# A change to a kernel

A Trainium2 kernel in raw Bass. Each change is traced through the code before it is run; then its result is given, and at the end why.

## The inputs

From the reference program:

~~~python
D_MODEL = 1024
BATCH = 1
SEQ = 512
DEPTH = 2
GRID_W = 64
CTX_LEN = 256
HEAD_DIM = 64
NORM_EPS = 1e-6
NA_HEADS = 8
NA_WIN_ROWS = 8
NA_WIN_COLS = 16
NA_W = NA_HEADS * HEAD_DIM
SW_HEADS = 8
SW_KV_HEADS = 2
SW_WINDOW = 128
SW_BLOCK = 128
SW_QW = SW_HEADS * HEAD_DIM
SW_KVW = SW_KV_HEADS * HEAD_DIM
ROPE_THETA = 10000.0
ROPE_FREQS = HEAD_DIM // 4
CONV_WIDTH = 512
CONV_K = 3
D_FF = -(-8 * D_MODEL // (3 * 256)) * 256
N_BRANCHES = 3
IN_SPLITS = (NA_W, NA_W, NA_W, SW_QW, SW_KVW, SW_KVW, CONV_WIDTH, CONV_WIDTH, CONV_WIDTH, N_BRANCHES * D_MODEL)
N_IN = sum(IN_SPLITS)
kernel_name = "hybrid_dit_natten_swa_shortconv"
_drawn_inputs = setup_inputs
def setup_inputs(seed: int = 0) -> dict:
    key = jax.random.key(seed)
    ks = jax.random.split(key, 20)
    f32 = jnp.float32
    def nrm(k, shape, scale):
        return jax.random.normal(k, shape, f32) * scale
    return {
        "x": nrm(ks[0], (BATCH, SEQ, D_MODEL), 1.0),
        "c": nrm(ks[1], (BATCH, D_MODEL), 1.0),
        "ctx": nrm(ks[2], (BATCH, CTX_LEN, D_MODEL), 1.0),
        "c_ctx": nrm(ks[3], (D_MODEL,), 1.0),
        "w_ada": nrm(ks[4], (DEPTH, D_MODEL, 6 * D_MODEL), 0.5 * D_MODEL ** -0.5),
        "b_ada": nrm(ks[5], (DEPTH, 6 * D_MODEL), 0.02),
        "norm1_g": 1.0 + nrm(ks[6], (DEPTH, D_MODEL), 0.02),
        "norm2_g": 1.0 + nrm(ks[7], (DEPTH, D_MODEL), 0.02),
        "w_in": nrm(ks[8], (DEPTH, D_MODEL, N_IN), D_MODEL ** -0.5),
        "b_gate": nrm(ks[9], (DEPTH, N_BRANCHES * D_MODEL), 0.02),
        "na_rpb": nrm(ks[10], (DEPTH, NA_HEADS, 2 * NA_WIN_ROWS - 1, 2 * NA_WIN_COLS - 1), 0.1),
        "sw_sink": nrm(ks[11], (DEPTH, SW_HEADS), 1.0),
        "conv_w": nrm(ks[12], (DEPTH, CONV_K, CONV_WIDTH), CONV_K ** -0.5),
        "w_br_a": nrm(ks[13], (DEPTH, NA_W, D_MODEL), NA_W ** -0.5),
        "w_br_b": nrm(ks[14], (DEPTH, SW_QW, D_MODEL), SW_QW ** -0.5),
        "w_br_c": nrm(ks[15], (DEPTH, CONV_WIDTH, D_MODEL), CONV_WIDTH ** -0.5),
        "w_o": nrm(ks[16], (DEPTH, D_MODEL, D_MODEL), D_MODEL ** -0.5),
        "w_ffn_up": nrm(ks[17], (DEPTH, D_MODEL, 2 * D_FF), D_MODEL ** -0.5),
        "w_ffn_down": nrm(ks[18], (DEPTH, D_FF, D_MODEL), D_FF ** -0.5),
        "final_norm_g": 1.0 + nrm(ks[19], (D_MODEL,), 0.02),
    }
def setup_inputs(seed=0):
    import zlib
    import numpy as np
    out = dict(_drawn_inputs(seed))
    spreads = {}
    factors = {'norm1_g': 5.477,
     'norm2_g': 26.578,
     'b_gate': 8.0,
     'na_rpb': 64.0,
     'sw_sink': 8.0,
     'final_norm_g': 7.929}
    for name, (base, spread) in spreads.items():
        noise = np.random.default_rng([zlib.crc32(name.encode()), seed]).standard_normal(out[name].shape)
        drawn = base * np.exp(spread * noise) if base else spread * noise
        out[name] = __import__('jax').numpy.asarray(drawn.astype(out[name].dtype))
    for name, factor in factors.items():
        out[name] = (out[name] * factor).astype(out[name].dtype)
    return out
~~~

## The kernel

This version passes the check below. Parts that the changes do not touch are left out, as marked.

~~~python
from contextlib import ExitStack
import concourse.bass as bass
from concourse import mybir
F32 = mybir.dt.float32
F32R = mybir.dt.float32r
ALU = mybir.AluOpType
ACT = mybir.ActivationFunctionType
AX = mybir.AxisListType
P = 128
D_MODEL = 1024
KC = D_MODEL // P
SEQ = 512
CTX = 256
TALL = SEQ + CTX
DEPTH = 2
GRID_W = 64
ROWS = SEQ // GRID_W
HD = 64
NA_HEADS = 8
WIN_ROWS, WIN_COLS = 8, 16
RPB = (2 * WIN_ROWS - 1) * (2 * WIN_COLS - 1)
RPB_W = 2 * WIN_COLS - 1
SW_HEADS = 8
PAIRS = 4
# ... lines 25 to 32 left out
QSCALE = HD ** -0.5
RPB_PAD = 8
SEG = (WIN_ROWS - 1) * RPB_W + 32
CT_QA, CT_KA, CT_VA, CT_QB, CT_KB, CT_VB, CT_X, CT_GB, CT_GC, CT_ZG = 0, 4, 8, 12, 16, 17, 18, 22, 26, 30
V_BADA, V_N1, V_N2, V_BGATE, V_CONV, V_FINAL, V_C, V_CC, V_END = 0, 48, 56, 64, 88, 100, 108, 116, 124
SH1, SC1, G1, SH2, SC2, G2 = range(6)
BAND0, BAND_END, CTX_END, SINK = 128, 512, 768, 768
class Stage:
    def __init__(self, name, layer, trips, blocks, ada, counts):
        self.name, self.layer, self.trips = name, layer, trips
# ... lines 43 to 45 left out
        self.per = len(blocks)
        self.ada = ada
        self.counts = counts
        self.base = {}
    def pos(self, tag):
        return self.tags.index(tag)
# ... lines 52 to 55 left out
    tiles = []
# ... lines 57 to 67 left out
    _, _, width, band, _ = tile
    cols = [(v, BAND_END - width - BAND0 + P * n) for n, v in enumerate(band)]
    cols += [(4, BAND_END - BAND0), (5, BAND_END - BAND0 + P)]
    return [cols[n:n + 2] for n in range(0, len(cols), 2)]
def plan():
    stages = []
    def add(name, layer, trips, blocks=(), ada=None, **counts):
        if ada:
            counts.update(ada_rows_copied=ada[2], ada_cols_done=ada[2], ada_cols_added=ada[2])
        stages.append(Stage(name, layer, trips, list(blocks), ada, counts))
# ... lines 78 to 81 left out
    for l in range(DEPTH):
        nt = len(attention_tiles("A", l))
        ga = sum(len(chunk_groups(t)) for t in attention_tiles("A", l))
# ... lines 85 to 101 stand in the diff
            y_step=3, c_done=1, c_hi=1, c_lo=1)
        add("mergeC", l, 8, with_ada(merge) if ahead else merge, (l + 1, 0, 1) if ahead else None,
# ... lines 104 to 117 left out
    for st in stages:
        st.block = block
        block += st.trips * st.per
        st.base = dict(totals)
# ... lines 122 to 124 left out
def build(nc, x, c, ctx, c_ctx, w_ada, b_ada, norm1_g, norm2_g, w_in, b_gate, rpb, sw_sink, conv_w,
          w_br_a, w_br_b, w_br_c, w_o, w_up, w_down, final_g, ident_in, masks_a, masks_b, rope_in, comb_in,
          out):
    stage_of, stages, totals = plan()
# ... lines 129 to 131 left out
    for st, i, k in blocks:
# ... lines 133 to 135 left out
    for b, (st, i, k) in enumerate(blocks):
# ... lines 137 to 140 left out
    with stack:
        def sb(where, name, shape, dt=F32):
            return where.enter_context(nc.sbuf_tensor(name, shape, dt))
        def sem(name):
            return stack.enter_context(nc.semaphore(name))
        x_t = sb(stack, "x_t", [P, KC, TALL])
        h_hi = sb(stack, "h_hi", [P, KC, TALL], F32R)
        h_lo = sb(stack, "h_lo", [P, KC, TALL], F32R)
# ... lines 149 to 151 left out
        ident = sb(stack, "ident", [P, P])
# ... lines 153 to 175 left out
        with ExitStack() as r:
# ... lines 177 to 185 stand in the diff
                q_lo = sb(r2, "q_lo_t", [P, TALL], F32R)
                k_hi = sb(r2, "k_hi_t", [P, 640 + CTX], F32R)
                k_lo = sb(r2, "k_lo_t", [P, 640 + CTX], F32R)
                v_hi = sb(r2, "v_hi_t", [P, TALL], F32R)
# ... lines 190 to 193 left out
                    probs = sb(r3, "probs", [P, 2, 2, 644])
# ... lines 195 to 199 left out
                    v_fm = sb(r3, "v_fm", [P, TALL])
# ... lines 201 to 216 left out
        with ExitStack() as r:
            r.enter_context(nc.sbuf_tensor("under_y", [P, 3 * TALL], F32))
            y_fm = sb(r, "y_fm", [P, KC, SEQ])
            y_tok = sb(r, "y_tok", [P, 2, D_MODEL])
        psum = stack.enter_context(nc.psum_tensor("psum", [P, 8 * 512], F32))
        def bank(n, width=512):
            return psum[:, 512 * n:512 * n + width]
# ... lines 224 to 235 left out
        s_ms = sem("mean_square_step")
# ... lines 237 to 241 left out
        s_rpb = sem("rpb_loaded")
# ... lines 243 to 247 left out
        WI = w_in.rearrange("l (kc p) (ct f) -> l ct p kc f", p=P, f=P)
# ... lines 249 to 256 left out
        def block_source(st, i, k):
            l, name = st.layer, st.name
            slot = w_raw[:, st.slots[k], :]
            def cols(kc):
                return slot[:, 0:kc * P].rearrange("p (kc f) -> p kc f", f=P)
            tag = st.tags[k]
            if st.ada and tag[0] == "a":
                al, first, n = st.ada
# ... lines 265 to 272 stand in the diff
                d = cols(KC // 2)
                first = KC // 2 * int(tag[1])
# ... lines 275 to 298 left out
        def block_at(st, i, k):
            if isinstance(i, int):
                b = st.block + i * st.per + k
                if b >= len(blocks):
                    return None
                return (*blocks[b], b)
            assert k < 2 * st.per
            return (st, i + k // st.per, k % st.per, i * st.per + (st.block + k))
# ... lines 307 to 313 left out
        def passes(eng, st, body, first=0):
            for i in range(first):
                body(i)
            if st.trips > first + 1:
                with eng.Fori(first, st.trips - 1) as i:
                    body(i)
            body(st.trips - 1)
        def at(st, name, i, k):
            return i * st.counts[name] + (st.base.get(name, 0) + k)
        def wait(eng, st, name, i, k=None):
            v = at(st, name, i, st.counts[name] if k is None else k)
            if not (isinstance(v, int) and v <= 0):
                eng.wait_ge(s[name], v)
        def wait_block(eng, st, i, k):
            eng.wait_ge(s_block, block_at(st, i, k)[3] + 1)
        def wait_lo(eng, b):
            if isinstance(b, int) and b < by_vector:
                eng.wait_ge(s_wlov, b + 1)
            else:
                eng.wait_ge(s_wlo, b + 1)
        def slot_distance(blk):
            st, i, k, b = blk
# ... lines 336 to 341 stand in the diff
        def wait_total(eng, st, name):
            v = st.base.get(name, 0)
            if v > 0:
                eng.wait_ge(s[name], v)
        def segs(width):
            return [(0, 0, SEQ)] + ([(1, SEQ, TALL)] if width == TALL else [])
        def width_of(l):
            return TALL if l == 0 else SEQ
        def perm(ap):
            return ap.rearrange("p (r c) -> p c r", c=GRID_W)
        def grid(ap):
            return ap.rearrange("p (c r) -> p c r", r=ROWS)
        def chunk(t, i, k, n=2):
            if isinstance(i, int):
                return t[:, n * i + k, :]
            return t[:, :, :].rearrange("p (c k) t -> p c k t", k=n)[:, i, k, :]
        def x_chunk(i, k, n):
            return chunk(x_t, i, k, n)
        def tile_of(t, i):
            return t[:, i, :]
        pair = tile_of
        def ada_col(l, e, piece, i, k):
# ... lines 364 to 370 left out
        def sink_col(l, e, i):
            return sink[:, l, 4 * e:4 * e + 4].rearrange("p (a b) -> p a b", b=1)[:, i, :]
# ... lines 373 to 396 stand in the diff
                    pieces.append((perm(d[:, 0:SEQ])[:, c0:c0 + P // ROWS, :], grid(src)))
                else:
                    pieces.append((d[:, q0:q0 + P], src))
            return pieces
        block = stack.enter_context(nc.Block())
        @block.sync
        def _(sp):
# ... lines 404 to 425 left out
            def load(blk):
# ... lines 427 to 430 left out
                if not (isinstance(last, int) and last < 0):
                    sp.wait_ge(s_whi, last + 1)
                    wait_lo(sp, last)
                for dst, src in block_source(st, i, k):
                    sp.dma_start(dst, src).then_inc(s_load[st.slots[k]], 16)
            first = stage_of["ada", 0]
# ... lines 437 to 445 stand in the diff
                        sp.dma_start(rpb_back[:, h, :], src).then_inc(s_rpb, 16)
                def body(i, st=st):
                    for k in range(st.per):
                        load(block_at(st, i, k + 2))
                if st.per:
                    passes(sp, st, body)
            for t in range(SEQ // P):
                sp.wait_ge(s_ytok, t + 1)
                sp.dma_start(out[0, t * P:(t + 1) * P, :], y_tok[:, t % 2, :]).then_inc(s_out[t % 2], 16)
            for n in range(2):
                sp.wait_ge(s_out[n], 16 * (SEQ // P // 2))
        @block.gpsimd
        def _(pool):
# ... lines 459 to 486 left out
            for st in stages:
                if st.name == "out" or (st.name == "down1"):
                    number += 1
                    if st.name == "out":
                        wait(pool, stage_of["split", st.layer], "h_lo_done", 3)
                    else:
                        wait(pool, stage_of["up1", st.layer], "act_lo", HALF_FF - 1)
                    new_sum(number)
# ... lines 495 to 505 stand in the diff
                        ins.then_inc(s["bias_done"], 1)
                    for k in range(st.per):
# ... lines 508 to 524 stand in the diff
                b = block_at(st, i, k)[3]
# ... lines 526 to 540 left out
            def project(*args, **kw):
                for _ in steps(*args, **kw):
                    pass
            def together(*parts):
                for _ in zip(*parts):
                    pass
                for part in parts:
                    for _ in part:
                        pass
# ... lines 550 to 596 left out
            def stage_norm(st, width, number):
# ... lines 598 to 601 left out
                pe.wait_ge(s["sq_added"], sums[before, (number - 1) // 2 if number == 1 else (number - 2) // 2])
# ... lines 603 to 620 stand in the diff
                        for m, (q, kk) in enumerate(((q_hi, k_hi), (q_hi, k_lo), (q_lo, k_hi))):
                            if width:
                                pe.matmul(psum[:, base + BAND_END - width:base + BAND_END],
                                          q[rows_, q0:q0 + P], kk[rows_, k0:k0 + width],
                                          start=m == 0, stop=m == 2)
# ... lines 626 to 638 stand in the diff
                        if gg >= 2:
# ... lines 640 to 657 stand in the diff
                        if g == len(groups) - 1:
                            ins.then_inc(s["o_done"], 1)
                    turn(0)
# ... lines 661 to 679 stand in the diff
                wait(pe, merge, "mix_done", 7)
                if merge.ada:
                    wait(pe, merge, "ada_cols_added", 7)
            def stage_bkv(st):
# ... lines 684 to 690 stand in the diff
                width = width_of(st.layer)
                def body(i):
                    wait(pe, st, "o_lo", i, 0)
                    project(st, i, 0, 0, h_hi, h_lo, 4, width, last=False)
                    project(st, i, 1, 0, h_hi, h_lo, 4, width, first=False, kc0=4)
                    attention(st, "B", i)
                passes(pe, st, body)
# ... lines 698 to 709 stand in the diff
                    wait(pe, st, "gate_ready", i, 0)
                    project(st, i, st.pos("z"), 0, h_hi, h_lo, KC, width)
# ... lines 712 to 721 left out
                def body(i):
                    wait(pe, st, "c_done", i, 0)
                    for k in range(3):
                        project(st, i, k, 2 * k, h_hi, h_lo, KC, width)
# ... lines 726 to 730 left out
                def body(i):
                    for k in range(2):
                        wait(pe, st, "x_updated", i, k - 1)
                        project(st, i, k, 2 * k, h_hi, h_lo, KC, width,
                                ready=ready if isinstance(i, int) and i == 0 and k == 0 else None)
# ... lines 736 to 772 left out
            for l in range(DEPTH):
# ... lines 774 to 780 stand in the diff
                stage_merge(stage_of["mergeB", l])
                stage_c(stage_of["C", l])
# ... lines 783 to 798 left out
        def _(act):
# ... lines 800 to 810 left out
            def copy(dst, src, scale=1.0):
                return act.activation(dst, src, ACT.Identity, scale=scale)
            warmed = [0]
            def warm(function):
                n = warmed[0]
                warmed[0] += 1
                act.activation(warm_sb[:, n:n + 1], ones[:, 0:1], function)
# ... lines 818 to 852 left out
            def stage_norm(st, width, number, shift):
                root(width, number)
                def body(i):
                    for k in range(2):
                        wait(act, st, "normed", i, k + 1)
                        for e, t0, t1 in segs(width):
                            ins = act.activation(chunk(h_hi, i, k)[:, t0:t1], normed_t[:, k, t0:t1], ACT.Identity,
                                                 bias=ada_col(st.layer, e, shift, i, k))
                        ins.then_inc(s["h_hi_done"], 1)
                passes(act, st, body)
            def qk_hi(pieces, name, scale):
# ... lines 864 to 873 stand in the diff
                        return
# ... lines 875 to 884 stand in the diff
                    groups = chunk_groups(tile)
# ... lines 886 to 892 stand in the diff
                        turned(1)
                    exps(n + 1, 1)
                    if len(groups) > 2:
                        turned(2)
                    g0 += len(groups)
                    wait(act, st, "o_done", i, n + 1)
# ... lines 899 to 921 stand in the diff
# ... lines 922 to 925 left out
            def stage_bkv(st):
# ... lines 927 to 929 left out
                swap_halves(st, 0, bank(2))
                wait(act, st, "rope_step", 0)
# ... lines 932 to 942 stand in the diff
                    split_hi(block_at(st, i, 2))
# ... lines 944 to 988 left out
                def body(i):
                    for k in range(2):
                        copy(chunk(h_hi, i, k)[:, 0:width], chunk(merged, i, k)[:, 0:width])\
                            .then_inc(s["h_hi_done"], 1)
# ... lines 993 to 1003 left out
            def stage_up(st):
                width = width_of(st.layer)
                warm(ACT.Silu)
                def body(i):
# ... lines 1008 to 1010 left out
                    act.activation(silu_sb[:, 0:width], psum[:, 0:width], ACT.Silu).then_inc(s["silu_done"], 1)
                    split_hi(block_at(st, i, 3))
                    wait(act, st, "act_done", i)
                    copy(tile_of(a_hi, i)[:, 0:width], act_sb[:, 0:width]).then_inc(s["act_hi"], 1)
# ... lines 1015 to 1022 stand in the diff
                stage_merge(stage_of["mergeB", l])
                stage_c(stage_of["C", l])
# ... lines 1025 to 1038 left out
        def _(dve):
            prime(dve, "ada_cols_added", "masked", "o_lo", "mix_done", "mixed", "u_done", "c_done", "x_updated",
                  "act_done", "h_lo_done", "c_lo", "act_lo")
            def rest(dst, src, hi, scale=1.0):
                return dve.scalar_tensor_tensor(dst, src, scale, hi.bitcast(F32), ALU.mult, ALU.subtract)
# ... lines 1044 to 1091 left out
            def stage_norm(st, width, number, which, shift):
                modulation(st, which, (SC1, SC2)[which], (V_N1, V_N2)[which], number)
                inverse(width, number)
                def body(i):
# ... lines 1096 to 1102 left out
                    for k in range(2):
# ... lines 1104 to 1109 left out
                        ins.then_inc(s["h_lo_done"], 1)
                passes(dve, st, body)
            def qk_lo(st, i, his, pieces, name, scale):
                wait(dve, st, name + "_hi", i)
# ... lines 1114 to 1130 stand in the diff
                           .then_inc(s["sunk"], 1)
                        wait(dve, st, "sunk", i, e + 1)
                    if width:
                        if kind == "A":
# ... lines 1135 to 1143 left out
                        dve.tensor_tensor(at_, at_, by, ALU.add).then_inc(s["masked"], 1)
# ... lines 1145 to 1148 left out
                def normalise(n):
# ... lines 1150 to 1152 left out
                    for e in range(2):
                        wait(dve, st, "inv_done", i, 2 * n + e + 1)
                        c0 = BAND_END - tiles[n][2] - BAND0
                        part = probs[:, n % 2, e, c0:CTX_END - BAND0]
                        dve.tensor_scalar(part, part, rinv[:, n % 2, e:e + 1], None, ALU.mult)\
                           .then_inc(s["p_done"], 1)
                if kind == "A":
# ... lines 1160 to 1173 stand in the diff
                    for g in range(1, len(groups)):
                        turned(g)
                    g0 += len(groups)
                    wait(dve, st, "o_hi", i, n + 1)
                    for (dst, src), (hi, _) in zip(out_pieces(br_lo, kind, i, n, tile[0]),
# ... lines 1179 to 1191 stand in the diff
                dve.tensor_tensor(rc[:], src, rope[:, 0, :], ALU.mult).then_inc(s["rope_step"], 1)
                dve.tensor_tensor(rs[:], swap[:], rope[:, 1, :], ALU.mult).then_inc(s["rope_step"], 1)
                wait(dve, st, "rope_step", i, 2)
                dve.tensor_tensor(rc[:], rc[:], rs[:], ALU.add).then_inc(s["rope_step"], 1)
                wait(dve, st, "rope_step", i, 3)
            def stage_bkv(st):
# ... lines 1198 to 1204 stand in the diff
                    rotate(st, i, bank(0))
                    qk_lo(st, i, [(q_hi[:, a:b], None) for a, b in parts],
                          [(q_lo[:, a:b], rc[:] if a == 0 else bank(1, CTX)) for a, b in parts], "q", QSCALE)
                    attention(st, "B", i)
# ... lines 1209 to 1265 left out
                def body(i):
                    for k in range(2):
                        wait(dve, st, "h_hi_done", i, k + 1)
                        rest(chunk(h_lo, i, k)[:, 0:width], chunk(merged, i, k)[:, 0:width],
                             chunk(h_hi, i, k)[:, 0:width]).then_inc(s["h_lo_done"], 1)
# ... lines 1271 to 1284 left out
            def stage_up(st):
# ... lines 1286 to 1295 left out
                passes(dve, st, body)
# ... lines 1297 to 1303 stand in the diff
                stage_merge(stage_of["mergeB", l])
# ... lines 1305 to 1321 left out
    ident = np.eye(P, dtype=np.float32)
# ... lines 1323 to 1338 left out
def kernel(**inputs):
# ... lines 1340 to 1344 left out
    def give(name, a):
        a = np.ascontiguousarray(a)
        arrays[f"in_{name}"] = a
        args.append(nc.dram_tensor(f"in_{name}", a.shape, mybir.dt.from_np(a.dtype), kind="ExternalInput").ap())
# ... lines 1349 to 1360 left out
~~~

## The check

Each version is built for the chip and then run in the instruction-level simulator with its race detector on. The run must end, and the outputs must be finite and agree with the reference within bounds. A version can fail by a data race, a semaphore race, a deadlock, NaN or inf, wrong values, a read of memory that it has not written, or a refusal by the build. The simulator fills memory that was never written with NaN and refuses most reads of bytes that still belong to an earlier tile. The race detector takes semaphore waits and drains, with what follows from them, as order. Queue order serves between TensorE's matmuls and transposes, except in the row-tile case below; on another engine it does not order a compute instruction's write after an earlier compute instruction's read, whatever the distance. It also counts as data races, when nothing orders them, two engines on one PSUM bank and 32-partition quadrant, reads included; two matmuls from different row tiles of one tiling mode into one bank and quadrant; and two Pool instructions in which different Q7 cores both read or both write the same 16 partitions, the cores being counted from each operand's start partition. A wait on an engine's compute instruction covers its earlier compute instructions. Most reads of SBUF or PSUM bytes last written under another tensor's name are refused, padding included.

## Change 1, to the kernel above

~~~diff
--- before.py
+++ after.py
@@ -85,17 +85,21 @@
         gb = sum(len(chunk_groups(t)) for t in attention_tiles("B", l))
         now, ahead = l == 0, l + 1 < DEPTH
         add("norm1", l, 4, normed=2, h_hi_done=2, h_lo_done=2)
-        att = dict(q_hi=1, q_lo=1, scores_done=2 * nt, max_done=2 * nt, exp_done=2 * nt,
+        att = dict(scores_done=2 * nt, max_done=2 * nt, exp_done=2 * nt,
                    masked=8, inv_done=2 * nt, p_done=2 * nt, o_done=nt, o_hi=nt, o_lo=nt)
-        add("A", l, PAIRS, [("q", 2), ("k", 0), ("v", 1)], k_hi=1, k_lo=1, v_copied=1, vt_done=1,
-            v_hi=1, v_lo=1, bias_done=1, pt_done=ga, pt_hi=ga, pt_lo=ga, **att)
+        qkv = [("q", 2), ("k", 0), ("v", 1)]
+        made = dict(q_hi=1, q_lo=1, k_hi=1, k_lo=1, v_copied=1)
+        used = dict(vt_done=1, v_hi=1, v_lo=1, bias_done=1, pt_done=ga, pt_hi=ga, pt_lo=ga, **att)
+        add("A0", l, 1, qkv, **made)
+        add("A", l, PAIRS - 1, qkv, **made, **used)
+        add("Az", l, 1, **used)
         merge = [("z", 0), ("m", 1)]
         add("mergeA", l, 8, with_ada(merge) if now else merge, (l, ADA_FIRST, 1) if now else None,
             gate_ready=1, mix_done=1)
         add("Bkv", l, 1, [("k", 0), ("v", 1)], k_hi=1, k_lo=1, v_copied=1, vt_done=1, v_hi=1,
             v_lo=1, swapped=1, rope_step=3)
         add("B", l, PAIRS, [("q0", 0), ("q1", 1)], pt_done=gb, pt_hi=gb, pt_lo=gb, swapped=1, rope_step=3,
-            sunk=2, **att)
+            sunk=2, q_hi=1, q_lo=1, **att)
         add("mergeB", l, 8, with_ada(merge) if now else merge, (l, ADA_FIRST + 8, 1) if now else None,
             gate_ready=1, mix_done=1, mixed=1)
         add("C", l, 4, [("x", 2), ("c", 0), ("b", 1)], cx_copied=1, u_done=1,
@@ -177,9 +181,12 @@
             br_hi = sb(r, "br_hi", [P, PAIRS, TALL], F32R)
             br_lo = sb(r, "br_lo", [P, PAIRS, TALL], F32R)
             with ExitStack() as r2:
-                rpb_back = sb(r2, "rpb_back", [P, NA_HEADS, SEG])
-                rpb_seg = sb(r2, "rpb_seg", [P, NA_HEADS, 256])
-                bias = sb(r2, "bias", [P, 3, 2, 2 * P])
+                rpb_seg = sb(r2, "rpb_seg", [P, NA_HEADS, SEG])
+                v_fm_a = sb(r2, "v_fm_a", [P, TALL])
+                with ExitStack() as r3:
+                    rpb_back = sb(r3, "rpb_back", [P, NA_HEADS, SEG])
+                with ExitStack() as r3:
+                    bias = sb(r3, "bias", [P, 3, 2, 2 * P])
             merged = sb(r, "merged", [P, KC, TALL])
             with ExitStack() as r2:
                 q_hi = sb(r2, "q_hi_t", [P, TALL], F32R)
@@ -265,8 +272,8 @@
                 unit, half = int(tag[1:]) // 2, int(tag[1:]) % 2
                 return [(slot.rearrange("p (kc f) -> p kc f", f=ADA_W),
                          WADA[al, i * n + (first + unit), :, 4 * half:4 * half + 4])]
-            if name == "A":
-                return [(cols(KC), WI[l, i + dict(q=CT_QA, k=CT_KA, v=CT_VA)[tag]])]
+            if name in ("A0", "A"):
+                return [(cols(KC), WI[l, i + dict(q=CT_QA, k=CT_KA, v=CT_VA)[tag] + (1 if name == "A" else 0)])]
             if name == "Bkv":
                 return [(cols(KC), WI[l, dict(k=CT_KB, v=CT_VB)[tag]])]
             if name == "B":
@@ -336,6 +343,11 @@
             return distance[b] if isinstance(b, int) else distance[st.block + st.per + k]
         def h_ready(st):
             return lambda eng, kc: wait(eng, st, "h_lo_done", kc // 2, kc % 2 + 1)
+        def wait_before(eng, st, name, i):
+            if name in st.counts:
+                wait(eng, st, name, i, 0)
+            else:
+                wait_total(eng, st, name)
         def prime(eng, *names):
             for name in names:
                 eng.sem_inc(s[name], PRIMED[name])
@@ -373,24 +385,28 @@
         def rpb_runs(i, e):
             seg = rpb_seg[:, :, :].rearrange("p (i e) w -> p i e w", e=2)[:, i, e, :]
             return bass.AP(seg.tensor, seg.offset, [list(seg.ap[0]), [1, 32], [RPB_W, ROWS]])
-        def q_pieces_a(dst, width):
-            out_ = [(grid(dst[:, 0:SEQ]), perm(bank(0)))]
-            return out_ + ([(dst[:, SEQ:TALL], bank(1, CTX))] if width == TALL else [])
+        def score_base(kind, e):
+            return 768 + 512 * e if kind == "A" else 1024 * (1 + e)
+        def turn_bank(kind, g):
+            return (6, 4 if kind == "A" else 0)[g % 2]
+        def out_bank(kind, n):
+            return (7, 5 if kind == "A" else 1)[n % 2]
+        def q_pieces_a(dst, width, b):
+            out_ = [(grid(dst[:, 0:SEQ]), perm(bank(b)))]
+            return out_ + ([(dst[:, SEQ:TALL], bank(b + 1, CTX))] if width == TALL else [])
         def k_pieces_a(dst):
             src = perm(bank(2))
             return [(grid(dst[:, 64:64 + SEQ]), src), (grid(dst[:, 0:64]), src[:, 56:64, :]),
                     (grid(dst[:, 576:640]), src[:, 0:8, :]), (dst[:, 640:640 + CTX], bank(3, CTX))]
-        def v_pieces(kind):
-            if kind == "B":
-                return [(v_fm[:, :], psum[:, 2048:2048 + TALL])]
-            src = perm(bank(4))
-            return [(grid(v_fm[:, 64:SEQ]), src[:, 0:56, :]), (grid(v_fm[:, 0:64]), src[:, 56:64, :]),
-                    (v_fm[:, SEQ:TALL], bank(5, CTX))]
+        def v_pieces_a():
+            src = perm(bank(0))
+            return [(grid(v_fm_a[:, 64:SEQ]), src[:, 0:56, :]), (grid(v_fm_a[:, 0:64]), src[:, 56:64, :]),
+                    (v_fm_a[:, SEQ:TALL], bank(1, CTX))]
         def out_pieces(dst, kind, i, n, q0):
             pieces = []
             for e in range(2):
                 part = slice(HD * e, HD * e + HD)
-                src = bank((7, 1)[n % 2])[part, P * e:P * e + P]
+                src = bank(out_bank(kind, n))[part, P * e:P * e + P]
                 d = dst[part, i, :]
                 if kind == "A" and q0 < SEQ:
                     c0 = q0 // ROWS
@@ -437,9 +453,9 @@
             load(block_at(first, 0, 0))
             load(block_at(first, 0, 1))
             for st in stages:
-                if st.name == "A":
+                if st.name == "A0":
                     wait_total(sp, st, "masked")
-                    wait(sp, stage_of["norm1", st.layer], "h_lo_done", 3)
+                    wait(sp, stage_of["norm1", st.layer], "h_lo_done", 0, 1)
                     for h in range(NA_HEADS):
                         off = RPB_PAD + (st.layer * NA_HEADS + h) * RPB - 8
                         src = bass.AP(rpb.tensor, off, [[1, P // ROWS], [RPB_W, ROWS], [1, SEG]])
@@ -495,11 +511,12 @@
                 if st.name == "load":
                     add_squares(st, 0, 8)
                 def body(i, st=st):
-                    if st.name == "A":
+                    if st.name in ("A", "Az"):
+                        pair_ = i if st.name == "A" else PAIRS - 1
                         wait(pool, st, "masked", i, 0)
                         for v in range(3):
                             for e in range(2):
-                                run = rpb_runs(i, e)
+                                run = rpb_runs(pair_, e)
                                 ins = pool.tensor_tensor(
                                     bias[:, v, e, :].rearrange("p (b r) -> p b r", r=8), run,
                                     mask_a[:, v, :].rearrange("p (b r) -> p b r", r=8), ALU.add)
@@ -508,17 +525,16 @@
                         split_lo(block_at(st, i, k + 2))
                     if st.name in ("out", "down1"):
                         add_squares(st, i, 2)
-                if st.name == "A":
+                if st.per or st.name == "Az":
+                    passes(pool, st, body)
+                if st.name == "A0":
                     pool.wait_ge(s_const, 16 * CONSTS)
                     pool.wait_ge(s_rpb, 16 * NA_HEADS * (st.layer + 1))
-                    wait(pool, stage_of["norm1", st.layer], "h_lo_done", 3)
                     back = rpb_back[:, :, :]
-                    pool.tensor_copy(rpb_seg[:, :, 0:SEG],
+                    pool.tensor_copy(rpb_seg[:, :, :],
                                      bass.AP(back.tensor, back.offset + SEG - 1,
                                              [list(back.ap[0]), [SEG, NA_HEADS], [-1, SEG]])).then_inc(s_rpbf, 1)
                     pool.wait_ge(s_rpbf, st.layer + 1)
-                if st.per:
-                    passes(pool, st, body)
         @block.tensor
         def _(pe):
             def steps(st, i, k, dst, rhs_hi, rhs_lo, nk, width, first=True, last=True, kc0=0, ready=None):
@@ -603,18 +619,24 @@
                 for _, t0, t1 in segs(width):
                     ins = pe.matmul(psum[:, t0:t1], ones[:], ssum[:, t0:t1], start=True, stop=True)
                 ins.then_inc(s_sumsq, 1)
-            def stage_v(st, i):
-                wait(pe, st, "v_copied", i)
+            def values_turn(st, i, v_fm_, b):
+                wait_before_next(st, i)
                 for t in range(6):
-                    ins = pe.transpose(psum[:, 6 * 512 + t * P:6 * 512 + (t + 1) * P], v_fm[:, t * P:(t + 1) * P],
+                    ins = pe.transpose(psum[:, b * 512 + t * P:b * 512 + (t + 1) * P], v_fm_[:, t * P:(t + 1) * P],
                                        ident[:])
                 ins.then_inc(s["vt_done"], 1)
-            def attention(st, kind, i):
+            def wait_before_next(st, i):
+                if st.name == "Bkv":
+                    wait(pe, st, "v_copied", i)
+                else:
+                    wait_before(pe, st, "v_copied", i)
+            def attention(st, kind, i, ahead=None, tail=None):
                 tiles = attention_tiles(kind, st.layer)
+                N = len(tiles)
                 def scores(n):
                     q0, k0, width, _, _ = tiles[n]
                     for e in range(2):
-                        base = 1024 * (1 + e)
+                        base = score_base(kind, e)
                         rows_ = slice(HD * e, HD * e + HD)
                         if n > 0:
                             wait(pe, st, "exp_done", i, 2 * (n - 1) + e + 1)
@@ -626,13 +648,26 @@
                             ins = pe.matmul(psum[:, base + BAND_END:base + CTX_END], q[rows_, q0:q0 + P],
                                             kk[rows_, 640:640 + CTX], start=m == 0, stop=m == 2)
                         ins.then_inc(s["scores_done"], 1)
-                wait(pe, st, "q_lo", i)
+                def fill(part, count):
+                    for _ in range(count if part else 0):
+                        next(part, None)
+                share = [KC * (n + 1) // (N - 1) - KC * n // (N - 1) for n in range(N - 1)][::-1] + [0]
+                if kind == "A":
+                    wait_before(pe, st, "q_lo", i)
+                    wait_before(pe, st, "k_lo", i)
+                else:
+                    wait(pe, st, "q_lo", i)
                 scores(0)
+                if kind == "A":
+                    values_turn(st, i, v_fm_a, 0)
                 g0 = 0
                 for n, tile in enumerate(tiles):
-                    if n + 1 < len(tiles):
+                    if n + 1 < N:
                         scores(n + 1)
                     groups = chunk_groups(tile)
+                    if n == 0 and kind == "A":
+                        wait(pe, st, "v_lo", i)
+                    fill(ahead, max(share[n] - 1, 0))
                     wait(pe, st, "p_done", i, 2 * n + 2)
                     def turn(g):
                         gg = g0 + g
@@ -640,18 +675,19 @@
                             wait(pe, st, "pt_lo", i, gg - 1)
                         for m, (_, col) in enumerate(groups[g]):
                             for e in range(2):
-                                ins = pe.transpose(bank((6, 0)[gg % 2])[:, (2 * m + e) * P:(2 * m + e + 1) * P],
-                                                   probs[:, n % 2, e, col:col + P], ident[:])
+                                ins = pe.transpose(
+                                    bank(turn_bank(kind, gg))[:, (2 * m + e) * P:(2 * m + e + 1) * P],
+                                    probs[:, n % 2, e, col:col + P], ident[:])
                         ins.then_inc(s["pt_done"], 1)
                     def values(g):
                         gg = g0 + g
                         wait(pe, st, "pt_lo", i, gg + 1)
-                        if g == 0 and n >= 2:
-                            wait(pe, st, "o_lo", i, n - 1)
+                        if g == 0:
+                            wait(pe, st, "o_lo", i, max(n - 1, 0))
                         for m, (v, _) in enumerate(groups[g]):
                             cols = slice(2 * m * P, 2 * m * P + 2 * P)
                             for w, (vv, pp) in enumerate(((v_hi, pt_hi), (v_hi, pt_lo), (v_lo, pt_hi))):
-                                ins = pe.matmul(bank((7, 1)[n % 2], 2 * P), vv[:, v * P:(v + 1) * P],
+                                ins = pe.matmul(bank(out_bank(kind, n), 2 * P), vv[:, v * P:(v + 1) * P],
                                                 pp[:, gg % 2, cols],
                                                 start=g == 0 and m == 0 and w == 0,
                                                 stop=g == len(groups) - 1 and m == len(groups[g]) - 1 and w == 2)
@@ -661,19 +697,27 @@
                     for g in range(len(groups)):
                         if g + 1 < len(groups):
                             turn(g + 1)
+                        if g == 0:
+                            fill(ahead, min(share[n], 1))
+                        if n == N - 1:
+                            fill(tail, KC // 2 if g == 0 else 2)
                         values(g)
+                    if n == N - 1:
+                        fill(tail, KC)
                     g0 += len(groups)
+            def stage_a0(st):
+                width = width_of(st.layer)
+                ready = h_ready(stage_of["norm1", st.layer])
+                pe.wait_ge(s_ms, 2 * st.layer + 1)
+                together(*[steps(st, 0, st.pos(tag), b, h_hi, h_lo, KC, w, ready=ready)
+                           for tag, b, w in (("q", 4, width), ("k", 2, TALL), ("v", 0, TALL))])
             def stage_a(st):
                 width = width_of(st.layer)
-                wait(pe, stage_of["norm1", st.layer], "h_lo_done", 3)
-                def body(i):
-                    wait(pe, st, "o_lo", i, 0)
-                    for k, w in enumerate((width, TALL, TALL)):
-                        project(st, i, k, 2 * k, h_hi, h_lo, KC, w)
-                    stage_v(st, i)
-                    wait(pe, st, "k_lo", i)
-                    wait(pe, st, "v_lo", i)
-                    attention(st, "A", i)
+                def body(i):
+                    attention(st, "A", i, ahead=steps(st, i, st.pos("q"), 0, h_hi, h_lo, KC, width),
+                              tail=steps(st, i, st.pos("k"), 2, h_hi, h_lo, KC, TALL))
+                    wait(pe, st, "q_lo", i)
+                    project(st, i, st.pos("v"), 0, h_hi, h_lo, KC, TALL)
                 passes(pe, st, body)
             def after_merge(name, l):
                 merge = stage_of[name, l]
@@ -684,7 +728,7 @@
                 after_merge("mergeA", st.layer)
                 project(st, 0, 0, 2, h_hi, h_lo, KC, TALL)
                 project(st, 0, 1, 4, h_hi, h_lo, KC, TALL)
-                stage_v(st, 0)
+                values_turn(st, 0, v_fm, 6)
                 wait(pe, st, "k_lo", 0)
                 wait(pe, st, "v_lo", 0)
             def stage_b(st):
@@ -698,12 +742,9 @@
             def stage_merge(st):
                 width = width_of(st.layer)
                 kind = st.name[5]
-                prev = stage_of["C" if kind == "C" else kind, st.layer]
-                name = "c_lo" if kind == "C" else "o_lo"
-                if kind == "C":
-                    wait(pe, prev, "c_lo", 3)
-                else:
-                    wait(pe, prev, "o_lo", 3)
+                prev, done = {"A": ("Az", "o_lo"), "B": ("B", "o_lo"), "C": ("C", "c_lo")}[kind]
+                prev = stage_of[prev, st.layer]
+                wait(pe, prev, done, prev.trips - 1)
                 def body(i):
                     if st.ada:
                         ada_half(st, i, 0)
@@ -774,7 +815,9 @@
                 if l == 0:
                     stage_ada(stage_of["ada", l])
                 stage_norm(stage_of["norm1", l], TALL, 2 * l + 1)
+                stage_a0(stage_of["A0", l])
                 stage_a(stage_of["A", l])
+                attention(stage_of["Az", l], "A", 0)
                 stage_merge(stage_of["mergeA", l])
                 stage_bkv(stage_of["Bkv", l])
                 stage_b(stage_of["B", l])
@@ -864,10 +907,10 @@
                 for dst, src in pieces:
                     ins = copy(dst, src, scale)
                 ins.then_inc(s[name], 1)
-            def stage_vt(st, i):
+            def values_hi(st, i, b):
                 wait(act, st, "vt_done", i)
-                copy(v_hi[:], psum[:, 6 * 512:6 * 512 + TALL]).then_inc(s["v_hi"], 1)
-            def attention(st, kind, i):
+                copy(v_hi[:], psum[:, b * 512:b * 512 + TALL]).then_inc(s["v_hi"], 1)
+            def attention(st, kind, i, first_done=None, before_last=None):
                 tiles = attention_tiles(kind, st.layer)
                 def exps(n, e):
                     if n >= len(tiles):
@@ -875,10 +918,12 @@
                     wait(act, st, "max_done", i, 2 * n + e + 1)
                     c0, c1 = BAND_END - tiles[n][2], SINK + (kind == "B")
                     act.activation(probs[:, n % 2, e, c0 - BAND0:c1 - BAND0],
-                                   psum[:, 1024 * (1 + e) + c0:1024 * (1 + e) + c1], ACT.Exp,
+                                   psum[:, score_base(kind, e) + c0:score_base(kind, e) + c1], ACT.Exp,
                                    bias=nmax[:, n % 2, e:e + 1],
                                    accum_out=rsum[:, n % 2, e:e + 1]).then_inc(s["exp_done"], 1)
                 exps(0, 0)
+                if kind == "A":
+                    values_hi(st, i, 0)
                 exps(0, 1)
                 g0 = 0
                 for n, tile in enumerate(tiles):
@@ -886,7 +931,9 @@
                     def turned(g):
                         wait(act, st, "pt_done", i, g0 + g + 1)
                         w = 2 * P * len(groups[g])
-                        copy(pt_hi[:, (g0 + g) % 2, 0:w], bank((6, 0)[(g0 + g) % 2], w)).then_inc(s["pt_hi"], 1)
+                        copy(pt_hi[:, (g0 + g) % 2, 0:w], bank(turn_bank(kind, g0 + g), w)).then_inc(s["pt_hi"], 1)
+                    if n == len(tiles) - 1 and before_last:
+                        before_last()
                     turned(0)
                     exps(n + 1, 0)
                     if len(groups) > 1:
@@ -899,23 +946,35 @@
                     for dst, src in out_pieces(br_hi, kind, i, n, tile[0]):
                         ins = copy(dst, src)
                     ins.then_inc(s["o_hi"], 1)
+                    if n == 0 and first_done:
+                        first_done()
+            def v_out(st, i):
+                wait_block(act, st, i, st.pos("v"))
+                for dst, src in v_pieces_a():
+                    ins = copy(dst, src)
+                ins.then_inc(s["v_copied"], 1)
+            def stage_a0(st):
+                wait(act, stage_of["norm1", st.layer], "h_lo_done", 3)
+                wait_block(act, st, 0, st.pos("q"))
+                qk_hi(q_pieces_a(q_hi, width_of(st.layer), 4), "q_hi", QSCALE)
+                wait_block(act, st, 0, st.pos("k"))
+                qk_hi(k_pieces_a(k_hi), "k_hi", 1.0)
+                v_out(st, 0)
+                split_hi(block_at(st, 0, 3))
+                split_hi(block_at(st, 0, 4))
             def stage_a(st):
                 width = width_of(st.layer)
-                wait(act, stage_of["norm1", st.layer], "h_lo_done", 3)
-                def body(i):
-                    split_hi(block_at(st, i, 2))
-                    wait_block(act, st, i, 0)
-                    qk_hi(q_pieces_a(q_hi, width), "q_hi", QSCALE)
+                def body(i):
+                    def next_q():
+                        wait_block(act, st, i, st.pos("q"))
+                        qk_hi(q_pieces_a(q_hi, width, 0), "q_hi", QSCALE)
+                    attention(st, "A", i, lambda: split_hi(block_at(st, i, 2)), next_q)
+                    wait_block(act, st, i, st.pos("k"))
+                    qk_hi(k_pieces_a(k_hi), "k_hi", 1.0)
                     split_hi(block_at(st, i, 3))
-                    wait_block(act, st, i, 1)
-                    qk_hi(k_pieces_a(k_hi), "k_hi", 1.0)
-                    wait_block(act, st, i, 2)
-                    for dst, src in v_pieces("A"):
-                        ins = copy(dst, src)
-                    ins.then_inc(s["v_copied"], 1)
+                    v_out(st, i)
                     split_hi(block_at(st, i, 4))
-                    stage_vt(st, i)
-                    attention(st, "A", i)
+                warm(ACT.Exp)
                 passes(act, st, body)
             def swap_halves(st, i, src):
                 for e in range(2):
@@ -932,11 +991,9 @@
                 qk_hi([(k_hi[:, 0:SEQ], rc[:]), (k_hi[:, 640:640 + CTX], bank(3, CTX))], "k_hi", 1.0)
                 wait_block(act, st, 0, 1)
                 wait(act, st, "k_lo", 0)
-                for dst, src in v_pieces("B"):
-                    ins = copy(dst, src)
-                ins.then_inc(s["v_copied"], 1)
+                copy(v_fm[:, :], psum[:, 2048:2048 + TALL]).then_inc(s["v_copied"], 1)
                 split_hi(block_at(st, 0, 3))
-                stage_vt(st, 0)
+                values_hi(st, 0, 6)
             def stage_b(st):
                 width = width_of(st.layer)
                 def body(i):
@@ -1015,8 +1072,11 @@
                 passes(act, st, body)
             stage_ada(stage_of["ada", 0])
             for l in range(DEPTH):
+                split_hi(block_at(stage_of["A0", l], 0, 2))
                 stage_norm(stage_of["norm1", l], TALL, 2 * l + 1, SH1)
+                stage_a0(stage_of["A0", l])
                 stage_a(stage_of["A", l])
+                attention(stage_of["Az", l], "A", 0)
                 stage_merge(stage_of["mergeA", l])
                 stage_bkv(stage_of["Bkv", l])
                 stage_b(stage_of["B", l])
@@ -1114,17 +1174,17 @@
                 for (dst, src), (hi, _) in zip(pieces, his):
                     ins = rest(dst, src, hi, scale)
                 ins.then_inc(s[name + "_lo"], 1)
-            def stage_vt(st, i):
+            def values_lo(st, i, b):
                 wait(dve, st, "v_hi", i)
-                rest(v_lo[:], psum[:, 6 * 512:6 * 512 + TALL], v_hi[:]).then_inc(s["v_lo"], 1)
-            def attention(st, kind, i):
+                rest(v_lo[:], psum[:, b * 512:b * 512 + TALL], v_hi[:]).then_inc(s["v_lo"], 1)
+            def attention(st, kind, i, before_last=None):
                 tiles = attention_tiles(kind, st.layer)
                 marks = [0]
                 def front(n, e):
                     if n >= len(tiles):
                         return
                     q0, _, width, band, variant = tiles[n]
-                    base = 1024 * (1 + e)
+                    base = score_base(kind, e)
                     wait(dve, st, "scores_done", i, 2 * n + e + 1)
                     if kind == "B" and n == 0:
                         dve.tensor_copy(psum[:, base + SINK:base + SINK + 1], sink_col(st.layer, e, i))\
@@ -1160,14 +1220,18 @@
                     wait(dve, st, "bias_done", i)
                 front(0, 0)
                 front(0, 1)
+                if kind == "A":
+                    values_lo(st, i, 0)
                 g0 = 0
                 for n, tile in enumerate(tiles):
                     groups = chunk_groups(tile)
                     def turned(g):
                         wait(dve, st, "pt_hi", i, g0 + g + 1)
                         par, w = (g0 + g) % 2, 2 * P * len(groups[g])
-                        rest(pt_lo[:, par, 0:w], bank((6, 0)[par], w), pt_hi[:, par, 0:w]).then_inc(s["pt_lo"], 1)
+                        rest(pt_lo[:, par, 0:w], bank(turn_bank(kind, par), w), pt_hi[:, par, 0:w]).then_inc(s["pt_lo"], 1)
                     normalise(n)
+                    if n == len(tiles) - 1 and before_last:
+                        before_last()
                     front(n + 1, 0)
                     turned(0)
                     front(n + 1, 1)
@@ -1179,13 +1243,16 @@
                                                    out_pieces(br_hi, kind, i, n, tile[0])):
                         ins = rest(dst, src, hi)
                     ins.then_inc(s["o_lo"], 1)
+            def stage_a0(st):
+                width = width_of(st.layer)
+                qk_lo(st, 0, q_pieces_a(q_hi, width, 4), q_pieces_a(q_lo, width, 4), "q", QSCALE)
+                qk_lo(st, 0, k_pieces_a(k_hi), k_pieces_a(k_lo), "k", 1.0)
             def stage_a(st):
                 width = width_of(st.layer)
                 def body(i):
-                    qk_lo(st, i, q_pieces_a(q_hi, width), q_pieces_a(q_lo, width), "q", QSCALE)
+                    attention(st, "A", i, lambda: qk_lo(st, i, q_pieces_a(q_hi, width, 0),
+                                                        q_pieces_a(q_lo, width, 0), "q", QSCALE))
                     qk_lo(st, i, k_pieces_a(k_hi), k_pieces_a(k_lo), "k", 1.0)
-                    stage_vt(st, i)
-                    attention(st, "A", i)
                 passes(dve, st, body)
             def rotate(st, i, src):
                 wait(dve, st, "swapped", i)
@@ -1198,7 +1265,7 @@
                 rotate(st, 0, bank(2))
                 qk_lo(st, 0, [(k_hi[:, 0:SEQ], None), (k_hi[:, 640:640 + CTX], None)],
                       [(k_lo[:, 0:SEQ], rc[:]), (k_lo[:, 640:640 + CTX], bank(3, CTX))], "k", 1.0)
-                stage_vt(st, 0)
+                values_lo(st, 0, 6)
             def stage_b(st):
                 parts = [(0, SEQ)] + ([(SEQ, TALL)] if st.layer == 0 else [])
                 def body(i):
@@ -1297,7 +1364,9 @@
             stage_ada(stage_of["ada", 0])
             for l in range(DEPTH):
                 stage_norm(stage_of["norm1", l], TALL, 2 * l + 1, 0, SH1)
+                stage_a0(stage_of["A0", l])
                 stage_a(stage_of["A", l])
+                attention(stage_of["Az", l], "A", 0)
                 stage_merge(stage_of["mergeA", l])
                 stage_bkv(stage_of["Bkv", l])
                 stage_b(stage_of["B", l])
~~~

### Trace

1. Hunks in order.
- Plan: "A" splits into "A0" (1 trip; blocks q slot 2, k slot 0, v slot 1; producer counts only), "A" (3 trips, same blocks plus attention counts) and "Az" (1 trip, no blocks). "B" names q_hi and q_lo in its own call, since they leave `att`.
- SBUF: rpb_seg becomes [P, 8, 249], v_fm_a is new, and rpb_back and bias now share bytes.
- block_source: "A" fetches weight column i + 1, "A0" column i.
- Helpers: wait_before, score_base, turn_bank and out_bank; q_pieces_a takes a bank; v goes through banks 0/1 into v_fm_a.
- SP: the table load hangs on "A0", and its h_lo_done wait becomes `(0, 1)` instead of 3.
- Pool: bias is built in "A" and "Az"; A0's low splits move ahead of the table reversal; a norm1 wait is removed.
- PE: `together` of q/k/v in A0, `ahead` and `tail` generators inside attention, a new tail for "A", and merge waits on Az.
- ACT: `split_hi(block_at(stage_of["A0", l], 0, 2))` is placed before stage_norm; a0 and a are rewritten.
- DVE: stage_a0, values_lo and before_last.

2. SBUF sizes. SEG = 7·31 + 32 = 249. rpb_seg takes 7968 B, v_fm_a 3072 B, and the larger of rpb_back (7968 B) and bias (6144 B) brings the total to 19008 B. The old three took 7968 + 8192 + 6144 = 22304 B. merged, over the same start, is 8·768·4 = 24576 B, so this group sets no new maximum.

3. Does the bias/rpb_back overlay collide? The layer 1 load first runs `wait_total(sp, st, "masked")`, which covers the DVE reads of bias and, through them, the Pool writes. Pool writes bias in "A" only after `pool.wait_ge(s_rpbf, st.layer + 1)`, by which time the reversal has read rpb_back. Both directions are ordered.

4. Banks in attention "A". score_base gives 768 and 1280. With width 256, e=0 covers 768+256 = 1024 to 1536 (bank 2) and e=1 covers 1536 to 2048 (bank 3). Turns use banks 6 and 4, outputs 7 and 5. The value transposes use columns 0 to 768 (banks 0 and 1), and `wait(pe, st, "v_lo", i)` stands before the first `fill(ahead, ...)` that reuses them. The tail writes banks 2 and 3 during the last tile; p_done of that tile was already waited for, and it follows its exps. These hold, assuming widths of at most 256 (attention_tiles is left out).

5. v_fm_a. ACT's v_out writes it under that name before v_copied, and values_turn waits for v_copied through wait_before. In Az, wait_before finds no such count and takes wait_total, which includes all four increments. The first read is covered.

6. SP lookahead. It starts with `load(block_at(first, 0, 0))` and `load(block_at(first, 0, 1))`; then each stage body runs `load(block_at(st, i, k + 2))` for each of its own blocks. So when a stage with blocks ends, exactly two blocks of what follows have been issued. norm1 is added without blocks. Before SP reaches the "A0" iteration, A0's blocks 0 (q) and 1 (k) are loaded. Block 2 (v) is issued only by A0's body, trip 0, k = 0.

7. What stands in front of that load? In the same iteration, for "A0", SP first executes `wait_total(sp, st, "masked")` and `wait(sp, stage_of["norm1", st.layer], "h_lo_done", 0, 1)`, then the eight table DMAs. The wait value is at = 0·2 + (base + 1), one more than everything counted before norm1. So v's load in layer 0 needs the first h_lo chunk of norm1 to be finished.

8. Who produces that h_lo chunk? DVE's stage_norm calls `inverse(width, number)` and then raises h_lo_done per chunk. On ACT, stage_norm calls `root(width, number)` and then raises h_hi_done after writing h_hi, from which the low remainder is formed. The DVE lines between are left out, but a low part is hi's remainder and cannot precede hi; the inverse of a root also needs ACT's root. So h_lo_done + 1 needs ACT to be inside stage_norm.

9. What stands before ACT's stage_norm? For l = 0 ACT runs `stage_ada`, then `split_hi(block_at(stage_of["A0", l], 0, 2))`, and only then `stage_norm`. block_at gives b = A0.block + 2, which is v in slot 1. The body of split_hi is left out, but it reads the raw weights that `sp.dma_start(dst, src).then_inc(s_load[st.slots[k]], 16)` brings in, so it must wait for that load's 16.

10. Might priming meet SP's wait? `prime(dve, ..., "h_lo_done", ...)` adds a fixed offset. PE reads of h depend on the same counts, so base has to include that offset for the passing kernel's waits to mean anything; the asked value is base + 1. The totals initialisation is left out, but an early release would leave the counted waits unsound in the old kernel too. Priming does not supply the extra one.

11. Might another SP line load v sooner? ada's last body call reaches A0.block + 1 at most, because its k + 2 ends at per + 1. No printed line loads block 2 earlier. The old order had no cycle: ACT called split_hi for block 2 inside stage_a's body, after norm1, while SP waited for norm1 before loading it. Moving the split above stage_norm reverses that dependency; relaxing SP's wait from 3 to (0, 1) does not reach zero.

12. The cycle in layer 0: SP waits for h_lo_done (base + 1) before loading A0 v. DVE needs ACT's root and h_hi to raise it. ACT is held in split_hi waiting for A0 v's load. Pool does not break it: its split of the same block also needs the load. PE's stage_norm produces sums but not h_lo_done. Each engine's stream is followed in order, so nothing behind a blocked wait can run.

13. Remaining places. Dropping Pool's norm1 wait and shortening SP's could let rpb_back be written while norm1 scratch is in use, but the placement of normed_t is left out. The `together` in A0 needs v's high part as well; it lies behind the same cycle.

14. Weighing. The cycle holds on every schedule and is met in layer 0 before any attention work, ahead of the possible scratch overlap of step 13. The uncertainty lies in the unseen body of split_hi and the seeding of totals. The forecast is that execution stops with SP, ACT and DVE waiting on one another.

Verdict before the run: it deadlocks (chance of passing: 6 in 100).

### Result

The version deadlocked.

~~~text
DeadlockException: Deadlock detected!
simulate(): machine quiescent with 6 timeline(s) still parked — deadlock:
  Core 0: SP waits for DVE, DVE waits for ACT, ACT waits for SP.
  The program has branches, so an instruction said to be still to come may never run.
  Core 0: SP is stuck at I-127 (DMACopy, kernel.py:462): h_lo_done (Sem115) is 2 and must be >= 3. DVE I-13619 (TensorScalarPtr, kernel.py:1166) would add 1, but comes 16 instructions after I-13546, where DVE is stuck; 23 more instructions would add to it.
  Core 0: DVE is stuck at I-13546 (Reciprocal, kernel.py:1150): rstd_ready (Sem162) is 0 and must be >= 1. ACT I-10497 (Activation, kernel.py:894) would add 1, but comes 3 instructions after I-10494, where ACT is stuck; 4 more instructions would add to it.
  Core 0: ACT is stuck at I-10494 (EventSemaphore, just before kernel.py:853): w_loaded1 (Sem150) is 80 and must be >= 96. SP I-137 (DMACopy, kernel.py:451) would add 16, but comes 9 instructions after I-127, where SP is stuck; 63 more instructions would add to it.
  Core 0: PE is stuck at I-2827 (EventSemaphore, just before kernel.py:551): mean_square_step (Sem161) is 0 and must be >= 1. DVE I-13546 (Reciprocal, kernel.py:1150) would add 1, but DVE is stuck at it; 4 more instructions would add to it.
  Core 0: PL is stuck at I-1501 (EventSemaphore, just before kernel.py:499): w_hi_done (Sem152) is 18 and must be >= 19. ACT I-10495 (Activation, kernel.py:853) would add 1, but comes 1 instruction after I-10494, where ACT is stuck; 147 more instructions would add to it.
~~~

## Trying a fix

Step 12's cycle: SP holds h_lo_done 2 of 3, DVE rstd_ready 0 of 1, ACT w_loaded1 80 of 96. A0's v must load before SP's norm1 wait. Separately, Az passes i = 0, so `out_pieces` rewrites pair 0 and leaves pair 3 unwritten; it needs `PAIRS - 1`.

~~~diff
--- before.py
+++ after.py
@@ -455,4 +455,5 @@
             for st in stages:
                 if st.name == "A0":
+                    load(block_at(st, 0, 2))
                     wait_total(sp, st, "masked")
                     wait(sp, stage_of["norm1", st.layer], "h_lo_done", 0, 1)
@@ -462,5 +463,5 @@
                         sp.dma_start(rpb_back[:, h, :], src).then_inc(s_rpb, 16)
                 def body(i, st=st):
-                    for k in range(st.per):
+                    for k in range(1 if st.name == "A0" else 0, st.per):
                         load(block_at(st, i, k + 2))
                 if st.per:
@@ -944,5 +945,6 @@
                     g0 += len(groups)
                     wait(act, st, "o_done", i, n + 1)
-                    for dst, src in out_pieces(br_hi, kind, i, n, tile[0]):
+                    pair_ = PAIRS - 1 if st.name == "Az" else i
+                    for dst, src in out_pieces(br_hi, kind, pair_, n, tile[0]):
                         ins = copy(dst, src)
                     ins.then_inc(s["o_hi"], 1)
@@ -1240,6 +1242,7 @@
                     g0 += len(groups)
                     wait(dve, st, "o_hi", i, n + 1)
-                    for (dst, src), (hi, _) in zip(out_pieces(br_lo, kind, i, n, tile[0]),
-                                                   out_pieces(br_hi, kind, i, n, tile[0])):
+                    pair_ = PAIRS - 1 if st.name == "Az" else i
+                    for (dst, src), (hi, _) in zip(out_pieces(br_lo, kind, pair_, n, tile[0]),
+                                                   out_pieces(br_hi, kind, pair_, n, tile[0])):
                         ins = rest(dst, src, hi)
                     ins.then_inc(s["o_lo"], 1)
~~~

SP issues v before its norm1 wait, so ACT can pass the split and reach the root. The loop then starts at 1, so each block still loads once and in order, and slot counts stay. Az now writes pair 3 on ACT and DVE. The weakened table wait, with norm1 scratch left out, remains the main risk of a hidden race; unseen step boundaries in `fill` are another. A pass is somewhat more likely than not. Chance of passing: 66 in 100.

The patched version stopped with an error in the simulator.

~~~text
RuntimeError: I-3010: start=True matmul into psum clears the has_written bits of its PSUM bank on partitions 0-127 while an accumulation group is still open there (no stop=True yet): that group's next start=False matmul would overwrite its partial sums instead of accumulating
~~~

### A second try, on top of the first

The cycle is gone: PE has got past the stop in I-2827's region, and another fault that it hid now shows. The message names no source line; attention "A" likely raises it at I-3010. `score_base` gives 768 + 512e, so for e = 0 and width 256 the band scores occupy columns 1024 to 1280 and the context scores 1280 to 1536, both in bank 2; e = 1 repeats this in bank 3. In `scores`, at m = 0, the context matmul has start=True while the band group is open until m = 2. The old base, 1024, kept these groups in banks 2 and 3. The change to `score_base` set it off. Each group must close before the next starts: all three band products, then all three context products, which keeps the new bank layout.

~~~diff
--- before.py
+++ after.py
@@ -647,4 +647,5 @@
                                           q[rows_, q0:q0 + P], kk[rows_, k0:k0 + width],
                                           start=m == 0, stop=m == 2)
+                        for m, (q, kk) in enumerate(((q_hi, k_hi), (q_hi, k_lo), (q_lo, k_hi))):
                             ins = pe.matmul(psum[:, base + BAND_END:base + CTX_END], q[rows_, q0:q0 + P],
                                             kk[rows_, 640:640 + CTX], start=m == 0, stop=m == 2)
~~~

The band group stops before the context start clears the bank's bits, and clearing leaves the finished band data. Counts are unchanged: scores_done still follows the last context matmul. Kind "B" only sees its matmuls reordered across two banks. Other groups interleaved with scores use banks 0, 1 and 4 to 7, and the tail takes 2 and 3 after the last scores. The weakened norm1 wait and the left-out `steps` remain as risks; a pass is likely. Chance of passing: 76 in 100.

The patched version passed the check.

The run confirms that the stop over the open accumulation group is gone and that the three repairs together pass; it was not run on a chip. The patch cures the fault: three products per group now accumulate unbroken. The new bank layout and early split stay; only the band and context interleave goes.

The Az hunk was never run alone. Three wordings need correction: "must load before" overstates, since splitting v after `stage_norm` would also break the cycle; "in banks 2 and 3" holds for e = 0, while e = 1 had banks 4 and 5; "must close" is stricter than the chip's rule on the PSUM page, since with disjoint columns a start=True on the bank's first matmul alone would also keep both sums on a chip (not run).

## Why change 1 failed

Two rules decide this case. Each engine runs its stream in order, so a wait whose increment stands behind a wait that depends on it never ends. Before the change ACT split the first pair's v inside the attention stage, after norm1, so SP could hold that load back until then. Issuing it ahead of SP's norm1 wait removes an edge, with the early split kept.

The second rule is PSUM's. A start=True matmul clears the written-bits of its bank in the quadrants it writes, so another group open there loses its partial sum at its next matmul. The old score base put a pair's band and context scores in different banks, so interleaving them was harmless.

A chip would hang too (not run): the Trainium skill's "Debugging Trainium Hangs" names unsatisfiable semaphore waits as a cause of hangs. With the hang cured, the band scores would come out wrong without an error, by its "PSUM — Partial Sum Buffer".

The trace in hindsight. Steps 6 to 9 decided it. Steps 8 to 10 leaned on left-out bodies of `root`, `split_hi` and the seeding of totals. The first message bears them out: h_lo_done stands one short, so priming does not release SP. Step 13's scratch doubt is settled as far as the checker goes, since the patched version keeps the `(0, 1)` wait.

The trace missed two more faults. Step 4 checked which columns the scores cover and concluded "These hold", but did not ask which groups are open at once in a bank. It also passed over Az, which calls attention with i = 0 and so writes the wrong pair; no run showed that fault by itself, and the patched version selects `PAIRS - 1` there.

To carry over. When a consumer of a prefetched block is hoisted above a stage, check that the loader issues that block before any wait of its own that needs work standing behind the hoisted consumer. When the last loop trip becomes a stage of its own with i = 0, check every use of i as a data index. When PSUM offsets move, check which accumulation groups are open together in each bank, besides which columns overlap.
